# A change to a kernel

A Trainium2 kernel in Tile for eight cores. Each change is traced through the code before it is run; then its result is given, and at the end why.

## The inputs

From the reference program:

~~~python
D_MODEL = 1024
BATCH = 1
SEQ = 512
DEPTH = 1
CHUNK = 64
EPS = 1e-6
GMLP_BLOCK = 128
GMLP_GROUPS = 4
GMLP_GROUP_DIM = 128
GMLP_WIDTH = GMLP_GROUPS * GMLP_GROUP_DIM
HG_HEADS = 8
HG_DK = 128
HG_DV = D_MODEL // HG_HEADS
HG_WIDTH = HG_HEADS * HG_DK
HG_VWIDTH = HG_HEADS * HG_DV
N_BRANCH = 2
D_FF = 4 * D_MODEL
IN_SPLITS = (GMLP_WIDTH, GMLP_WIDTH, HG_WIDTH, HG_WIDTH, HG_VWIDTH, HG_VWIDTH, D_MODEL, D_MODEL)
IN_COLS = sum(IN_SPLITS)
kernel_name = "hybrid_gmlp_hgrn2_gated_trunk"
_drawn_inputs = setup_float32
def setup_float32(seed: int = 0) -> dict:
    key = jax.random.key(0)
    ks = jax.random.split(key, 16)
    n = jax.random.normal
    f32 = jnp.float32
    return {
        "x": n(ks[0], (BATCH, SEQ, D_MODEL), f32),
        "w_in": n(ks[1], (DEPTH, D_MODEL, IN_COLS), f32) * D_MODEL ** -0.5,
        "gmlp_ln_g": 1.0 + 0.05 * n(ks[2], (DEPTH, GMLP_WIDTH), f32),
        "gmlp_ln_b": 0.02 * n(ks[3], (DEPTH, GMLP_WIDTH), f32),
        "gmlp_ws": n(ks[4], (DEPTH, GMLP_GROUPS, GMLP_BLOCK, GMLP_BLOCK), f32) * GMLP_BLOCK ** -0.5,
        "gmlp_bs": 1.0 + 0.05 * n(ks[5], (DEPTH, GMLP_GROUPS, GMLP_BLOCK), f32),
        "w_up_a": n(ks[6], (DEPTH, GMLP_WIDTH, D_MODEL), f32) * GMLP_WIDTH ** -0.5,
        "hg_lb": 0.5 * n(ks[7], (DEPTH, HG_WIDTH), f32),
        "hg_norm_g": 1.0 + 0.05 * n(ks[8], (DEPTH, HG_DV), f32),
        "w_up_b": n(ks[9], (DEPTH, HG_VWIDTH, D_MODEL), f32) * HG_VWIDTH ** -0.5,
        "w_out": n(ks[10], (DEPTH, D_MODEL, D_MODEL), f32) * D_MODEL ** -0.5,
        "norm_mix": 1.0 + 0.05 * n(ks[11], (DEPTH, D_MODEL), f32),
        "norm_ffn": 1.0 + 0.05 * n(ks[12], (DEPTH, D_MODEL), f32),
        "w_ff1": n(ks[13], (DEPTH, D_MODEL, D_FF), f32) * D_MODEL ** -0.5,
        "w_ff2": n(ks[14], (DEPTH, D_FF, D_MODEL), f32) * (0.5 * D_FF ** -0.5),
        "final_norm": 1.0 + 0.05 * n(ks[15], (D_MODEL,), f32),
    }
def setup_float32(seed=0):
    import zlib
    import numpy as np
    out = dict(_drawn_inputs(seed))
    spreads = {}
    factors = {'gmlp_ln_g': 4.155,
     'gmlp_ln_b': 22.903,
     'gmlp_bs': 3.518,
     'hg_norm_g': 3.74,
     'norm_ffn': 3.98}
    for name, (base, spread) in spreads.items():
        noise = np.random.default_rng([zlib.crc32(name.encode()), seed]).standard_normal(out[name].shape)
        drawn = base * np.exp(spread * noise) if base else spread * noise
        out[name] = __import__('jax').numpy.asarray(drawn.astype(out[name].dtype))
    for name, factor in factors.items():
        out[name] = (out[name] * factor).astype(out[name].dtype)
    return out
def setup_inputs():
    return {k: jnp.asarray(v).astype(jnp.bfloat16) for k, v in setup_float32(0).items()}
~~~

## The kernel

This version passes the check below.

~~~python
import numpy as np
import ml_dtypes
from concourse import mybir
import concourse.bass as bass
BF = mybir.dt.bfloat16
F32 = mybir.dt.float32
AF = mybir.ActivationFunctionType
AL = mybir.AluOpType
ALL = ("core_a", "core_b", "hbm")
EPS = 1e-6
def input_shard_spec():
    return {
        "w_ff1": (None, None, ALL),
        "w_ff2": (None, ALL, None),
        "gmlp_ws": (None, ("core_a", "core_b"), None, None),
        "gmlp_bs": (None, ("core_a", "core_b"), None),
        "gmlp_ln_g": (None, ALL),
        "gmlp_ln_b": (None, ALL),
    }
def _consts():
    p = np.arange(128)
    ident = np.eye(128, dtype=np.float32)
    quad = (p[:, None] % 16 == p[None, :64] % 16).astype(np.float32)
    s = np.arange(32)[:, None]
    t = np.arange(32)[None, :]
    ms = [(s == t)]
    for b in (1, 2, 4, 8, 16):
        ms.append((s // (2 * b) == t // (2 * b)) & (s % (2 * b) < b) & (t % (2 * b) >= b))
    masks = np.tile(np.concatenate([m.astype(np.float32) for m in ms], axis=1), (4, 1))
    c = np.arange(32)
    sel = [(p[:, None] % 16 + 16 * i == c[None, :]).astype(np.float32) for i in range(2)]
    ex = (p[:, None] == c[None, :] // 16).astype(np.float32)
    cb = np.concatenate([ident, masks] + sel + [ex], axis=1).astype(ml_dtypes.bfloat16)
    cf = np.concatenate([ident, quad], axis=1)
    return cb, cf
def kernel(tc, ins, outs):
    nc = tc.nc
    G8 = [list(range(8))]
    cb_np, cf_np = _consts()
    cb_d = nc.inline_tensor(cb_np, name="constb")
    cf_d = nc.inline_tensor(cf_np, name="constf")
    win = ins["w_in"][0].rearrange("(k p) c -> p k c", p=128)
    xin = ins["x"][0]
    PE, DVE, ACT, POOL = (mybir.EngineType.PE, mybir.EngineType.DVE, mybir.EngineType.Activation,
                          mybir.EngineType.Pool)
    def after(inst, other):
        tc.add_manual_dep(inst.ins, other.ins.name,
                          mybir.DependencyInfo(mybir.DependencyClass.Sync, mybir.DependencyReason.DATA),
                          reason="paced load")
    sb = tc.sbuf_pool(name="sb", bufs=1)
    pool = sb.__enter__()
    T = lambda shape, dt, name: pool.tile(shape, dt, name=name)
    x = T([128, 4, 1024], BF, "x")
    for j in range(4):
        nc.sync.dma_start(out=x[:, j, :], in_=xin[128 * j:128 * j + 128, :])
    cb = T([128, 128 + 192 + 96], BF, "cb")
    nc.sync.dma_start(out=cb[:], in_=cb_d[:, :])
    pid = nc.sync.partition_id()
    vecs = T([18, 128], BF, "vecs")
    wf = T([128, 8, 128], BF, "wf")
    nc.sync.dma_start(out=wf[:], in_=win[:, :, bass.ds(pid * 128 + 2048, 128)])
    wq = T([128, 8, 128], BF, "wq")
    nc.sync.dma_start(out=wq[:], in_=win[:, :, bass.ds(pid * 128 + 1024, 128)])
    wuv = T([128, 8, 128], BF, "wuv")
    nc.sync.dma_start(out=wuv[:, :, 0:64], in_=win[:, :, bass.ds(pid * 64, 64)])
    nc.sync.dma_start(out=wuv[:, :, 64:128], in_=win[:, :, bass.ds(pid * 64 + 512, 64)])
    wi = T([128, 8, 128], BF, "wi")
    nc.sync.dma_start(out=wi[:], in_=win[:, :, bass.ds(pid * 128 + 3072, 128)])
    ws = T([128, 128], BF, "ws")
    lnr = T([1, 128], BF, "lnr")
    wo_ = T([128, 8, 128], BF, "wo_")
    nc.sync.dma_start(out=wo_[:], in_=win[:, :, bass.ds(pid * 128 + 4096, 128)])
    wg = T([128, 8, 256], BF, "wg")
    lg = nc.sync.dma_start(out=wg[:], in_=win[:, :, bass.ds(pid * 256 + 5120, 256)])
    fin = T([2, 2, 256], BF, "fin")
    cf = T([128, 192], F32, "cf")
    xo = T([64, 1024], BF, "xo")
    big = []
    def load(out, in_):
        i = nc.sync.dma_start(out=out, in_=in_)
        if len(big) >= 2:
            after(i, big[-2])
        big.append(i)
        return i
    load(xo[:], xin[bass.ds(pid * 64, 64), :])
    wua = T([128, 4, 1024], BF, "wua")
    uav = ins["w_up_a"][0].rearrange("(p a) m -> p a m", a=4)
    for i in range(2):
        load(wua[:, 2 * i:2 * i + 2, :], uav[:, 2 * i:2 * i + 2, :])
    wub = T([128, 8, 1024], BF, "wub")
    for i in range(4):
        load(wub[:, 2 * i:2 * i + 2, :],
             ins["w_up_b"][0, 256 * i:256 * i + 256, :].rearrange("(k p) c -> p k c", p=128))
    wout = T([128, 8, 1024], BF, "wout")
    lwo = [load(wout[:, 2 * i:2 * i + 2, :],
                ins["w_out"][0, 256 * i:256 * i + 256, :].rearrange("(k p) c -> p k c", p=128))
           for i in range(4)]
    wf1 = T([128, 8, 512], BF, "wf1")
    lw1 = [load(wf1[:, 4 * i:4 * i + 4, :],
                ins["w_ff1"][0, 512 * i:512 * i + 512, :].rearrange("(k p) c -> p k c", p=128))
           for i in range(2)]
    wf2 = T([128, 4, 1024], BF, "wf2")
    lw2 = [load(wf2[:, 2 * i:2 * i + 2, :],
                ins["w_ff2"][0, 256 * i:256 * i + 256, :].rearrange("(k p) c -> p k c", p=128))
           for i in range(2)]
    identb = cb[:, 0:128]
    masks = cb[:, 128:320].rearrange("p (l t) -> p l t", l=6)
    identf = cf[:, 0:128]
    quadf = cf[0:64, 128:192]
    ex2 = cb[0:2, 384:416]
    sel = [cb[:, 320:352], cb[:, 352:384]]
    st = T([128, 24], F32, "st")
    sta = T([128, 8, 24], F32, "sta")
    gt = T([128, 2, 8, 64], BF, "gt")
    gr = T([128, 8, 2, 64], BF, "gr")
    gm = T([64, 8, 64], BF, "gm")
    gmr = T([128, 4, 64], BF, "gmr")
    ob = T([128, 8, 64], BF, "ob")
    obr = T([128, 8, 64], BF, "obr")
    xs2 = [T([128, 2, 64], BF, f"xs2_{i}") for i in range(4)]
    xr2 = [T([128, 8, 2, 64], BF, f"xr2_{i}") for i in range(4)]
    xs = T([128, 4, 1024], BF, "xs")
    f2s = [xs[:, i, :] for i in range(4)]
    f2r = [T([128, 1024], BF, f"f2r_{i}") for i in range(4)]
    fo = [T([64, 256], BF, f"fo_{i}") for i in range(4)]
    fr = [T([64, 8, 256], BF, f"fr_{i}") for i in range(4)]
    SC = T([128, 4, 512], BF, "SC")
    warm = T([128, 512], BF, "warm")
    nc.vector.memset(warm[:], 0.0)
    epst = T([128, 1], F32, "epst")
    nc.vector.memset(epst[:], EPS)
    mh = T([128, 4], F32, "mh")
    nc.vector.memset(mh[:], -0.5)
    ones1 = T([1, 128], BF, "ones1")
    nc.vector.memset(ones1[:], 1.0)
    scd = SC[:].rearrange("p a (c t) -> p (a c) t", t=128)[:, 0:16:5, :]
    nc.vector.memset(scd, 0.0)
    ccm = tc.collective(replica_groups=G8, sems=16,
                        shared_outs=[t[:] for t in (sta, gr, gmr, obr, *xr2, *f2r, *fr)])
    cc = ccm.__enter__()
    def send(i, dst, src, **kw):
        inc = cc.remote_dma_broadcast_einops(dst[:], src[:], remote_sem=cc.sems[i], **kw)
        cc.wait_inc(cc.sems[i], inc, acquire=[dst[:]])
        return cc.last_trigger
    with tc.psum_pool(name="psA", bufs=1) as ps:
        ssx = T([128, 4, 2], F32, "ssx")
        rsx = T([128, 4], F32, "rsx")
        junk = T([128, 2, 1024], BF, "junk")
        hT = T([128, 8, 512], BF, "hT")
        vec = T([128, 18], F32, "vec")
        vmix = T([128, 8], F32, "vmix")
        def sq_act(j, c0, c1):
            nc.scalar.activation(junk[:, 0, c0:c1], x[:, j, c0:c1], AF.Square, accum_out=ssx[:, j, 0:1])
        def sq_dve(j, c0, c1, o):
            nc.vector.scalar_tensor_tensor(junk[:, 1, c0:c1], x[:, j, c0:c1], 1.0, x[:, j, c0:c1], AL.mult, AL.mult,
                                           accum_out=ssx[:, j, o:o + 1])
        def rstd(j, both):
            if both:
                nc.vector.scalar_tensor_tensor(rsx[:, j:j + 1], ssx[:, j, 0:1], 1024 * EPS, ssx[:, j, 1:2],
                                               AL.add, AL.add)
            else:
                nc.vector.tensor_scalar(rsx[:, j:j + 1], ssx[:, j, 0:1], 1024 * EPS, None, AL.add)
            nc.gpsimd.tensor_tensor(rsx[:, j:j + 1], rsx[:, j:j + 1], mh[:, 0:1], op=AL.pow)
        def scale(j):
            nc.vector.tensor_scalar(xs[:, j, :], x[:, j, :], rsx[:, j:j + 1], None, AL.mult)
        sig1 = T([1, 1], F32, "sig1")
        with tc.manual_schedule(engines={PE, DVE, ACT, POOL}):
            nc.scalar.activation(sig1[:], mh[0:1, 0:1], AF.Sigmoid)
            nc.gpsimd.dma_start(out=vecs[0:8, :], in_=ins["norm_mix"][0].rearrange("(k p) -> k p", p=128))
            nc.gpsimd.dma_start(out=vecs[8:16, :], in_=ins["norm_ffn"][0].rearrange("(k p) -> k p", p=128))
            nc.gpsimd.dma_start(out=vecs[16:17, :], in_=ins["hg_norm_g"][:, :])
            nc.gpsimd.dma_start(out=vecs[17:18, :], in_=ins["gmlp_bs"][0])
            wp = ps.tile([128, 512], F32, name="wp", tag="mm", bufs=3)
            for i in range(14):
                nc.tensor.matmul(wp[:], warm[:, 0:128], warm[:], start=True, stop=True)
            sq_act(0, 0, 1024)
            sq_dve(1, 512, 1024, 1)
            rstd(0, False)
            sq_act(1, 0, 512)
            sq_act(2, 0, 640)
            sq_dve(2, 640, 1024, 1)
            rstd(1, True)
            scale(0)
            sq_act(3, 0, 640)
            rstd(2, True)
            sq_dve(3, 640, 1024, 1)
            rstd(3, True)
            scale(1)
            scale(2)
            vp = ps.tile([128, 18], BF, name="vp", tag="sc", bufs=3)
            nc.tensor.transpose(vp[:], vecs[:], identb[0:18, 0:18])
            nc.vector.tensor_copy(vec[:], vp[:])
            nc.vector.tensor_scalar(vmix[:], vec[:, 0:8], 32.0, None, AL.mult)
            scale(3)
            for h in range(2):
                for k0, k1, eng, tag in ((0, 3, "a", ("tp", "mm")[h]), (3, 7, "v", ("tp", "mm")[h]), (7, 8, "v", "sc")):
                    tp = ps.tile([128, k1 - k0, 256], BF, name="tp", tag=tag, bufs=2 if tag == "tp" else 3)
                    for k in range(k0, k1):
                        for jj in range(2):
                            j = 2 * h + jj
                            nc.tensor.transpose(tp[:, k - k0, 128 * jj:128 * jj + 128],
                                                xs[:, j, 128 * k:128 * k + 128], identb)
                    for k in range(k0, k1):
                        dst = hT[:, k, 256 * h:256 * h + 256]
                        if eng == "a":
                            nc.scalar.activation(dst, tp[:, k - k0, :], AF.Copy, scale=vmix[:, k:k + 1])
                        else:
                            nc.vector.tensor_scalar(dst, tp[:, k - k0, :], vmix[:, k:k + 1], None, AL.mult)
            nc.gpsimd.dma_start(out=ws[:], in_=ins["gmlp_ws"][0, 0])
            nc.gpsimd.dma_start(out=lnr[:, 0:64], in_=ins["gmlp_ln_g"][:, :])
            nc.gpsimd.dma_start(out=lnr[:, 64:128], in_=ins["gmlp_ln_b"][:, :])
            nc.gpsimd.dma_start(out=fin[:], in_=ins["final_norm"][:].rearrange("(j g c) -> g j c", j=2, g=2))
            nc.gpsimd.dma_start(out=cf[:], in_=cf_d[:, :])
        def proj_col(w, c0, name):
            p = ps.tile([128, 512], F32, name=name, tag="mm", bufs=3)
            for i, k in enumerate((0, 3, 1, 4, 2, 5, 6, 7)):
                nc.tensor.matmul(p[:], w[:, k, c0:c0 + 128], hT[:, k, :], start=(i == 0), stop=(i == 7))
            return p
        fills = []
        done = {}
        def queue_rows(w, name, post):
            box = {}
            def mm(j, k):
                if not box:
                    box[0] = ps.tile([128, 4, 128], F32, name=name, tag="mm", bufs=3)
                nc.tensor.matmul(box[0][:, j, :], hT[:, k, 128 * j:128 * j + 128], w[:, k, :],
                                 start=(k == 0), stop=(k == 7))
                if j == 3 and k == 7:
                    post(box[0])
            for j in range(4):
                for k in range(8):
                    fills.append((mm, j, k))
        def fill(n):
            for _ in range(min(n, len(fills))):
                mm, j, k = fills.pop(0)
                mm(j, k)
        er = T([128, 4, 128], F32, "er")
        g2 = T([128, 4, 128], F32, "g2")
        dq = []
        def pop(n=1):
            for _ in range(min(n, len(dq))):
                dq.pop(0)()
        def post_uv(puv):
            nc.scalar.activation(er[:], puv[:], AF.Erf, scale=0.7071067811865476)
            def gelu(sl):
                nc.vector.scalar_tensor_tensor(g2[:, :, sl], er[:, :, sl], 1.0, puv[:, :, sl], AL.add, AL.mult)
            def bn(j):
                nc.vector.bn_stats(st[:, 6 * j:6 * j + 6], g2[:, j, 64:128])
            dq.append(lambda: None)
            dq.append(lambda: gelu(slice(64, 128)))
            dq.append(lambda: (bn(0), bn(1)))
            dq.append(lambda: (bn(2), bn(3), send(0, sta, st, repeat="R p f -> S p R f")))
            dq.append(lambda: gelu(slice(0, 64)))
        V = T([128, 4, 128], BF, "V")
        def post_i(pi):
            nc.scalar.copy(V[:], pi[:])
        so = T([128, 4, 128], F32, "so")
        szo = T([128, 4, 128], BF, "szo")
        zo_box = []
        def post_o(po_):
            nc.scalar.activation(so[:], po_[:], AF.Sigmoid)
            zo_box.append(po_)
        queue_rows(wuv, "puv", post_uv)
        queue_rows(wi, "pi", post_i)
        queue_rows(wo_, "po_", post_o)
        ms = tc.manual_schedule(engines={PE, DVE, ACT})
        ms.__enter__()
        f = T([128, 512], F32, "f")
        Pk = T([128, 512], BF, "Pk")
        for h in range(2):
            sl = slice(256 * h, 256 * h + 256)
            pf = ps.tile([128, 256], F32, name=f"pf{h}", tag="mm", bufs=3)
            for i, k in enumerate((0, 3, 1, 4, 2, 5, 6, 7)):
                nc.tensor.matmul(pf[:], wf[:, k, :], hT[:, k, sl], start=(i == 0), stop=(i == 7))
            nc.scalar.activation(f[:, sl], pf[:], AF.Sigmoid)
            nc.scalar.activation(Pk[:, sl], pf[:], AF.Sigmoid, scale=-1.0)
        tots = [f]
        for b in (1, 2, 4, 8, 16, 32, 64):
            n = 512 // (2 * b)
            t2 = T([128, n], F32, f"tot{b}")
            tv = tots[-1][:].rearrange("p (n h) -> p n h", h=2)
            nc.vector.tensor_tensor(t2[:], tv[:, :, 0], tv[:, :, 1], op=AL.mult)
            tots.append(t2)
        pq = proj_col(wq, 0, "pq")
        sq = T([128, 512], F32, "sq")
        q0 = T([128, 512], BF, "q0")
        Pq = T([128, 512], BF, "Pq")
        for h in range(2):
            sl = slice(256 * h, 256 * h + 256)
            nc.scalar.activation(sq[:, sl], pq[:, sl], AF.Sigmoid)
        def q0_half(h):
            sl = slice(256 * h, 256 * h + 256)
            nc.vector.tensor_tensor(q0[:, sl], pq[:, sl], sq[:, sl], op=AL.mult)
        def pq_half(h):
            sl = slice(256 * h, 256 * h + 256)
            nc.vector.tensor_tensor(Pq[:, sl], q0[:, sl], f[:, sl], op=AL.mult)
        SA = ps.tile([128, 3, 4, 32], F32, name="SA", tag="sc", bufs=3)
        SB = ps.tile([128, 3, 4, 32], F32, name="SB", tag="sc", bufs=3)
        MM = T([128, 6, 4, 32], BF, "MM")
        def small(S, l, Q, h):
            for i in range(8 * h, 8 * h + 8):
                j, r = divmod(i, 4)
                nc.tensor.matmul(S[32 * r:32 * r + 32, l, j, :], Pk[:, 32 * i:32 * i + 32], Q[:, 32 * i:32 * i + 32],
                                 start=True, stop=True)
        def update(b, h):
            n = 256 // (2 * b)
            sl = slice(256 * h, 256 * h + 256)
            tv = tots[b.bit_length() - 1][:].rearrange("p (n h) -> p n h", h=2)[:, n * h:n * h + n]
            q4 = Pq[:, sl].rearrange("p (n h b) -> p n h b", h=2, b=b)
            k4 = Pk[:, sl].rearrange("p (n h b) -> p n h b", h=2, b=b)
            if b == 64 and h == 1:
                for i in range(2):
                    nc.scalar.activation(k4[:, i, 0, :], k4[:, i, 0, :], AF.Copy, scale=tv[:, i, 1:2])
            else:
                eng = nc.gpsimd if h == 1 else nc.vector
                eng.tensor_tensor(k4[:, :, 0, :], k4[:, :, 0, :], tv[:, :, 1:2].broadcast_to([128, n, b]), op=AL.mult)
            nc.vector.tensor_tensor(q4[:, :, 1, :], q4[:, :, 1, :], tv[:, :, 0:1].broadcast_to([128, n, b]), op=AL.mult)
        def prep(i):
            if i == 0:
                wsp = ps.tile([128, 128], BF, name="wsp", tag="tp", bufs=2)
                nc.tensor.transpose(wsp[:], ws[:], identb)
                nc.scalar.copy(wsT[:], wsp[:])
                nc.gpsimd.memset(wsT[64:128, 0:64], 0.0)
            elif i == 1:
                lnp = ps.tile([128, 128], F32, name="lnp", tag="tp", bufs=2)
                nc.tensor.matmul(lnp[:], ones1[:], lnr[:], start=True, stop=True)
                nc.scalar.copy(lnb[:], lnp[:])
            elif i == 2:
                pxo = ps.tile([128, 8, 64], BF, name="pxo", tag="tp", bufs=2)
                for k in range(8):
                    nc.tensor.transpose(pxo[:, k, :], xo[:, 128 * k:128 * k + 128], identb[0:64, 0:64])
                nc.scalar.copy(xoT[:], pxo[:])
            else:
                pfn = ps.tile([64, 256], F32, name="pfn", tag="tp", bufs=2)
                for g in range(2):
                    nc.tensor.matmul(pfn[32 * g:32 * g + 32, :], ex2, fin[:, g, :],
                                     start=True, stop=True, tile_position=(0, 32 * g))
                nc.scalar.copy(finb[:], pfn[:])
        wsT = T([128, 128], BF, "wsT")
        lnb = T([128, 128], F32, "lnb")
        xoT = T([128, 8, 64], F32, "xoT")
        finb = T([64, 256], F32, "finb")
        mb = masks.unsqueeze(2).broadcast_to([128, 6, 4, 32])
        q0_half(0)
        pq_half(0)
        fill(18)
        small(SA, 0, q0, 0)
        q0_half(1)
        fill(6)
        for l, b in enumerate((1, 2, 4, 8, 16)):
            for h in range(2):
                if l == 0 and h == 1:
                    small(SA, 0, q0, 1)
                    pq_half(1)
                    fill(5)
                S, li = (SA, l + 1) if l < 2 else (SB, l - 2)
                small(S, li, Pq, h)
                update(b, h)
                fill(5 if l < 2 else 4)
                pop()
            if l >= 1:
                prep(l - 1)
            if l == 1:
                dq.append(lambda: nc.vector.tensor_tensor(MM[:, 0:3], SA[:], mb[:, 0:3], op=AL.mult))
        O1 = ps.tile([128, 4, 128], F32, name="O1", tag="sc", bufs=3)
        for h2 in range(2):
            for m in range(4 * h2, 4 * h2 + 4):
                j, h = divmod(m, 2)
                nc.tensor.matmul(O1[64 * h:64 * h + 32, j, 64 * h + 32:64 * h + 64], Pk[:, 64 * m:64 * m + 32],
                                 Pq[:, 64 * m + 32:64 * m + 64], start=True, stop=True)
            update(32, h2)
            fill(4)
            pop()
        pop(9)
        mv = T([128, 4, 2], F32, "mv")
        for j in range(4):
            nc.vector.bn_aggr(mv[:, j, :], sta[:, :, 6 * j:6 * j + 6])
        rl = T([128, 4], F32, "rl")
        nc.vector.tensor_scalar(rl[:], mv[:, :, 1], 4 * EPS, None, AL.add)
        nc.gpsimd.tensor_tensor(rl[:], rl[:], mh[:], op=AL.pow)
        O1b = ps.tile([128, 4, 64], F32, name="O1b", tag="sc", bufs=3)
        for h2 in range(2):
            for j in range(2 * h2, 2 * h2 + 2):
                nc.tensor.matmul(O1b[0:64, j, :], Pk[:, 128 * j:128 * j + 64], Pq[:, 128 * j + 64:128 * j + 128],
                                 start=True, stop=True)
            update(64, h2)
            fill(4)
        nc.vector.tensor_tensor(MM[:, 3:6], SB[:], mb[:, 3:6], op=AL.mult)
        for h in range(2):
            dst = scd[64 * h:64 * h + 32, :, 64 * h + 32:64 * h + 64]
            nc.scalar.copy(dst, O1[64 * h:64 * h + 32, :, 64 * h + 32:64 * h + 64])
        nc.scalar.copy(scd[0:64, :, 64:128], O1b[0:64])
        O3 = ps.tile([128, 2, 128], F32, name="O3", tag="tp", bufs=2)
        for p2 in range(2):
            nc.tensor.matmul(O3[:, p2, :], Pk[:, 256 * p2:256 * p2 + 128], Pq[:, 256 * p2 + 128:256 * p2 + 256],
                             start=True, stop=True)
        nc.vector.tensor_scalar(Pk[:, 0:128], Pk[:, 0:128], tots[7][:, 1:2], None, AL.mult)
        nc.vector.tensor_scalar(Pq[:, 384:512], Pq[:, 384:512], tots[7][:, 2:3], None, AL.mult)
        M3 = ps.tile([128, 4, 32], F32, name="M3", tag="tp", bufs=2)
        for l in range(6):
            nc.tensor.matmul(M3[:], identb, MM[:, l], start=(l == 0), stop=(l == 5))
        nc.scalar.copy(SC[:, 0, 128:256], O3[:, 0, :])
        nc.scalar.copy(SC[:, 2, 384:512], O3[:, 1, :])
        fill(4)
        O2 = ps.tile([128, 2, 256], F32, name="O2", tag="sc", bufs=3)
        for s2 in range(2):
            nc.tensor.matmul(O2[:, s2, :], Pk[:, 128 * s2:128 * s2 + 128], Pq[:, 256:512], start=True, stop=True)
        for r in range(4):
            nc.vector.tensor_copy(scd[32 * r:32 * r + 32, :, 32 * r:32 * r + 32], M3[32 * r:32 * r + 32])
        nc.scalar.copy(SC[:, 0:2, 256:512], O2[:])
        fill(96)
        po = [ps.tile([128, 2, 128], F32, name=f"po{h}", tag="mm", bufs=3) for h in range(2)]
        oss = T([128, 4], F32, "oss")
        ors = T([128, 4], F32, "ors")
        jo = junk[:, 0, 0:512].rearrange("p (j f) -> p j f", j=4)
        on = T([128, 4, 128], BF, "on")
        def o_mm(h):
            for j in range(2 * h, 2 * h + 2):
                for s in range(j + 1):
                    nc.tensor.matmul(po[h][:, j % 2, :], SC[:, s, 128 * j:128 * j + 128], V[:, s, :],
                                     start=(s == 0), stop=(s == j))
            for j in range(2 * h, 2 * h + 2):
                nc.scalar.activation(jo[:, j, :], po[h][:, j % 2, :], AF.Square, accum_out=oss[:, j:j + 1])
        def o_rs(h):
            sl = slice(2 * h, 2 * h + 2)
            nc.vector.tensor_scalar(ors[:, sl], oss[:, sl], 1.0 / 128, EPS, AL.mult, AL.add)
            nc.gpsimd.tensor_tensor(ors[:, sl], ors[:, sl], mh[:, sl], op=AL.pow)
        def o_on(h):
            for j in range(2 * h, 2 * h + 2):
                nc.vector.scalar_tensor_tensor(on[:, j, :], po[h][:, j % 2, :], ors[:, j:j + 1], szo[:, j, :],
                                               AL.mult, AL.mult)
        def o_tr(h):
            pot = ps.tile([128, 256], BF, name="pot", tag="tp", bufs=2)
            for j in range(2):
                nc.tensor.transpose(pot[:, 128 * j:128 * j + 128], on[:, 2 * h + j, :], identb)
            return nc.vector.tensor_scalar(ob[:, 4 * h:4 * h + 4].rearrange("p s f -> p (s f)"),
                                           pot[:], vec[:, 16:17], None, AL.mult)
        def gate(p, i, k0, k1):
            for k in range(k0, k1):
                nc.tensor.matmul(p[:], wg[:, k, 128 * i:128 * i + 128], hT[:, k, :], start=(k == 0), stop=(k == 7))
        vn = T([128, 4, 64], F32, "vn")
        vh = T([128, 4, 64], BF, "vh")
        pg0 = ps.tile([128, 512], F32, name="pg0", tag="sc", bufs=3)
        pg1 = ps.tile([128, 512], F32, name="pg1", tag="sc", bufs=3)
        for j in range(4):
            nc.vector.tensor_scalar(vn[:, j, :], g2[:, j, 64:128], mv[:, j, 0:1], rl[:, j:j + 1], AL.subtract, AL.mult)
        nc.vector.tensor_tensor(szo[:], zo_box[0][:], so[:], op=AL.mult)
        o_mm(0)
        o_rs(0)
        o_mm(1)
        o_rs(1)
        nc.vector.tensor_tensor(vn[:], vn[:], lnb[:, 0:64].unsqueeze(1).broadcast_to([128, 4, 64]), op=AL.mult)
        nc.vector.tensor_tensor(vh[:], vn[:], lnb[:, 64:128].unsqueeze(1).broadcast_to([128, 4, 64]), op=AL.add)
        o_on(0)
        o_on(1)
        gate(pg0, 0, 0, 8)
        nc.scalar.activation(gt[:, 0].rearrange("p s f -> p (s f)"), pg0[:], AF.Sigmoid)
        pm = ps.tile([128, 4, 64], F32, name="pm", tag="mm", bufs=3)
        nc.tensor.matmul(pm[:], wsT[:], vh[:], start=True, stop=True)
        o_tr(0)
        gate(pg1, 1, 0, 1)
        ob_last = o_tr(1)
        send(3, obr, ob, rearrange="R p S f -> S p R f")
        gmx = T([128, 4, 64], BF, "gmx")
        nc.vector.scalar_tensor_tensor(gmx[:], pm[:], vec[:, 17:18], g2[:, :, 0:64], AL.add, AL.mult)
        gate(pg1, 1, 1, 5)
        pgt = ps.tile([64, 512], BF, name="pgt", tag="tp", bufs=2)
        for j in range(4):
            nc.tensor.transpose(pgt[:, 128 * j:128 * j + 128], gmx[:, j, :], identb)
        nc.scalar.activation(gm[:].rearrange("p s f -> p (s f)"), pgt[:], AF.Copy, scale=0.5)
        send(2, gmr, gm, rearrange="R (b a) S f -> S (R b) a f", sizes=dict(a=4, b=16))
        gate(pg1, 1, 5, 8)
        g_last = nc.scalar.activation(gt[:, 1].rearrange("p s f -> p (s f)"), pg1[:], AF.Sigmoid)
        send(1, gr, gt, rearrange="R p i S f -> S p R i f")
        ms.__exit__(None, None, None)
    after(lwo[3], ob_last)
    after(lw1[0], g_last)
    ms = tc.manual_schedule(engines={PE, DVE, ACT, POOL})
    ms.__enter__()
    with tc.psum_pool(name="psB", bufs=1, reuse_waits="tile") as ps:
        grv = gr[:].rearrange("p r i f -> p (r i) f")
        mB = T([128, 8, 64], F32, "mB")
        mA = T([128, 8, 64], F32, "mA")
        mix = T([128, 8, 64], BF, "mix")
        for hh in range(2):
            yb = ps.tile([128, 4, 64], F32, name="yb", tag="y", bufs=3)
            for mm in range(4):
                m = 4 * hh + mm
                for k in range(8):
                    nc.tensor.matmul(yb[:, mm, :], wub[:, k, 128 * m:128 * m + 128], obr[:, k, :],
                                     start=(k == 0), stop=(k == 7))
            sl = slice(4 * hh, 4 * hh + 4)
            nc.vector.tensor_tensor(mB[:, sl], yb[:], grv[:, 8 + 4 * hh:12 + 4 * hh, :], op=AL.mult)
        for hh in range(2):
            ya = ps.tile([128, 4, 64], F32, name="ya", tag=("y", "m")[hh], bufs=(3, 1)[hh])
            for mm in range(4):
                m = 4 * hh + mm
                for a in range(4):
                    nc.tensor.matmul(ya[:, mm, :], wua[:, a, 128 * m:128 * m + 128], gmr[:, a, :],
                                     start=(a == 0), stop=(a == 3))
            sl = slice(4 * hh, 4 * hh + 4)
            nc.vector.tensor_tensor(mA[:, sl], ya[:], grv[:, 4 * hh:4 * hh + 4, :], op=AL.mult)
            nc.vector.tensor_tensor(mix[:, sl], mB[:, sl], mA[:, sl], op=AL.add)
        x2T = T([128, 2, 2, 4, 2, 16], F32, "x2T")
        px = [ps.tile([128, 2, 64], F32, name=f"px{i}", tag=f"h{i}", bufs=1) for i in range(4)]
        for kh in range(2):
            for qq in range(4):
                for mm in range(2):
                    m = 2 * qq + mm
                    for k in range(4 * kh, 4 * kh + 4):
                        nc.tensor.matmul(px[qq][:, mm, :], wout[:, k, 128 * m:128 * m + 128], mix[:, k, :],
                                         start=(kh == 0 and mm == 0 and k == 0), stop=(k == 7),
                                         skip_group_check=True)
                if kh == 1:
                    nc.vector.tensor_tensor(xs2[qq][:], px[qq][:], xoT[:, 2 * qq:2 * qq + 2], op=AL.add)
                    trig_x = send((4, 5, 14, 15)[qq], xr2[qq], xs2[qq], repeat="R p m f -> S p R m f")
        for i in lw2:
            after(i, trig_x)
        for k in range(4):
            nc.vector.tensor_scalar(wf1[:, k, :], wf1[:, k, :], vec[:, 8 + k:9 + k], None, AL.mult)
        x2h = T([128, 2, 2, 4, 2, 16], BF, "x2h")
        x2l = T([128, 2, 2, 4, 2, 16], BF, "x2l")
        for qq in range(4):
            v = lambda ap: ap.rearrange("p c (q b) -> p c q b", b=16)
            ix = (slice(None), qq // 2, slice(None), slice(None), qq % 2)
            nc.vector.tensor_tensor(x2T[ix], v(px[qq][:]), v(xoT[:, 2 * qq:2 * qq + 2]), op=AL.add)
        nc.gpsimd.tensor_copy(x2h[:], x2T[:])
        nc.gpsimd.tensor_tensor(x2l[:], x2T[:], x2h[:], op=AL.subtract)
        for k in range(4, 8):
            if k < 6:
                nc.vector.tensor_scalar(wf1[:, k, :], wf1[:, k, :], vec[:, 8 + k:9 + k], None, AL.mult)
            else:
                nc.scalar.activation(wf1[:, k, :], wf1[:, k, :], AF.Copy, scale=vec[:, 8 + k:9 + k])
        ph = [ps.tile([128, 512], F32, name=f"ph{i}", tag=f"h{i}", bufs=1) for i in range(3)]
        ph3 = [ps.tile([128, 256], F32, name=f"ph3{i}", tag=("h3", "y")[i], bufs=(1, 3)[i]) for i in range(2)]
        hid = T([128, 4, 512], BF, "hid")
        a2 = T([64, 4], F32, "a2")
        rlb = [T([128, 512], F32, f"rl{i}") for i in range(2)]
        def relu2(i, p, sl):
            rl1 = rlb[i % 2]
            nc.scalar.activation(rl1[:, sl], p[:], AF.Relu)
            nc.vector.tensor_tensor(hid[:, i, sl], rl1[:, sl], p[:], op=AL.mult)
        for ks in ((0, 1), (2, 3), (4, 5, 6, 7)):
            mv2 = {k: xr2[k // 2][:, :, k % 2, :].rearrange("p R (q r) -> p q R r", q=4) for k in ks}
            for i in range(3):
                for k in ks:
                    nc.tensor.matmul(ph[i][:], wf1[:, k, 128 * i:128 * i + 128], mv2[k],
                                     start=(k == 0), stop=(k == 7))
                if ks[-1] == 7:
                    relu2(i, ph[i], slice(0, 512))
            for c in range(2):
                for k in ks:
                    nc.tensor.matmul(ph3[c][:], wf1[:, k, 384:512], mv2[k][:, 2 * c:2 * c + 2],
                                     start=(k == 0), stop=(k == 7))
                if ks[-1] == 7:
                    relu2(3, ph3[c], slice(256 * c, 256 * c + 256))
        x2r = T([64, 4, 256], F32, "x2r")
        j2 = T([64, 4, 256], BF, "j2")
        ss2 = T([64, 4], F32, "ss2")
        pxr = [ps.tile([64, 2, 256], F32, name=f"pxr{i}", tag="y", bufs=3) for i in range(2)]
        for q in range(4):
            for c in range(2):
                for i, src in enumerate((x2h, x2l)):
                    for g in range(2):
                        nc.tensor.matmul(pxr[q // 2][32 * g:32 * g + 32, q % 2, 128 * c:128 * c + 128],
                                         src[:, g, c, q].rearrange("p g b -> p (g b)"), identb,
                                         start=(i == 0), stop=(i == 1), tile_position=(0, 32 * g))
        for h in range(2):
            nc.scalar.copy(x2r[:, 2 * h:2 * h + 2], pxr[h][:])
        for q in range(4):
            nc.scalar.activation(j2[:, q], x2r[:, q], AF.Square, accum_out=ss2[:, q:q + 1])
        ov = outs[0][0].flatten().rearrange("(R q p c) -> q p R c", R=8, q=4, p=64)
        x3 = T([64, 4, 256], F32, "x3")
        ss3 = T([64, 4], F32, "ss3")
        r3 = T([64, 4], F32, "r3")
        j3 = T([64, 256], BF, "j3")
        p2s = {}
        def ffn2(q, k0, k1):
            if k0 == 0:
                p2s[q] = [ps.tile([128, 512], F32, name="p2", tag=f"h{2 * (q % 2) + c}", bufs=1) for c in range(2)]
            for k in range(k0, k1):
                for c in range(2):
                    nc.tensor.matmul(p2s[q][c][:], hid[:, k, 128 * q:128 * q + 128], wf2[:, k, 512 * c:512 * c + 512],
                                     start=(k == 0), stop=(k == 3))
            if k1 == 4:
                nc.scalar.copy(f2s[q][:, 0:512], p2s[q][0][:])
                nc.vector.tensor_copy(f2s[q][:, 512:1024], p2s[q][1][:])
                send(6 + q, f2r[q], f2s[q], rearrange="R (S b) f -> S (R b) f", sizes=dict(b=16))
        def gather(q):
            pr = ps.tile([64, 256], F32, name="pr", tag="y", bufs=3)
            for i in range(2):
                for g in range(2):
                    c0 = 512 * g + 256 * i
                    nc.tensor.matmul(pr[32 * g:32 * g + 32, :], sel[i], f2r[q][:, c0:c0 + 256],
                                     start=(i == 0), stop=(i == 1), tile_position=(0, 32 * g))
            nc.vector.scalar_tensor_tensor(x3[:, q], pr[:], a2[:, q:q + 1], x2r[:, q], AL.mult, AL.add)
            nc.scalar.activation(j3[:], x3[:, q], AF.Square, accum_out=ss3[:, q:q + 1])
        def finish(q):
            pss3 = ps.tile([64, 1], F32, name="pss3", tag="m", bufs=1)
            nc.tensor.matmul(pss3[:], quadf, ss3[:, q:q + 1], start=True, stop=True)
            nc.scalar.activation(r3[:, q:q + 1], pss3[:], AF.Sqrt, bias=epst[0:64, :], scale=1.0 / 1024)
            nc.vector.reciprocal(r3[:, q:q + 1], r3[:, q:q + 1])
            nc.vector.scalar_tensor_tensor(fo[q][:], x3[:, q], r3[:, q:q + 1], finb[:], AL.mult, AL.mult)
            send(10 + q, fr[q], fo[q], repeat="R (g r) f -> S (r g) R f", sizes=dict(g=4))
            nc.sync.dma_start(out=ov[q], in_=fr[q][:])
        ffn2(0, 0, 4)
        pss = ps.tile([64, 4], F32, name="pss", tag="m", bufs=1)
        nc.tensor.matmul(pss[:], quadf, ss2[:], start=True, stop=True)
        nc.vector.tensor_scalar(a2[:], pss[:], 1.0 / 1024, EPS, AL.mult, AL.add)
        nc.vector.reciprocal(a2[:], a2[:])
        nc.scalar.activation(sig1[:], epst[0:1, :], AF.Sqrt)
        ffn2(1, 0, 4)
        for q in (2, 3):
            ffn2(q, 0, 2)
            gather(q - 2)
            ffn2(q, 2, 4)
            finish(q - 2)
        gather(2)
        gather(3)
        finish(3)
        finish(2)
    ms.__exit__(None, None, None)
    ccm.__exit__(None, None, None)
    sb.__exit__(None, None, None)
~~~

## The check

Each version is built for the chip and then run in the instruction-level simulator with its race detector on. The run must end, and the outputs must be finite and agree with the reference within bounds. A version can fail by a data race, a semaphore race, a deadlock, NaN or inf, wrong values, a read of memory that it has not written, or a refusal by the build. The simulator fills memory that was never written with NaN and refuses most reads of bytes that still belong to an earlier tile. Tile gives a tile its slot at its first write; tiles of one tag take their slots in the order in which the code first writes them, while other ready work may be reordered; a deadlock over slots is found when the kernel is built. The race detector takes semaphore waits and drains, with what follows from them, as order. Queue order serves between TensorE's matmuls and transposes, except in the row-tile case below; on another engine it does not order a compute instruction's write after an earlier compute instruction's read, whatever the distance. It also counts as data races, when nothing orders them, two engines on one PSUM bank and 32-partition quadrant, reads included; two matmuls from different row tiles of one tiling mode into one bank and quadrant; and two Pool instructions in which different Q7 cores both read or both write the same 16 partitions, the cores being counted from each operand's start partition. A wait on an engine's compute instruction covers its earlier compute instructions. Most reads of SBUF or PSUM bytes last written under another tensor's name are refused, padding included.

## Change 1, to the kernel above

~~~diff
--- before.py
+++ after.py
@@ -2,6 +2,7 @@
 import ml_dtypes
 from concourse import mybir
 import concourse.bass as bass
+from concourse.libnrt import PhysicalAddress, get_dma_mask_from_physical, logical_to_physical_core_id
 BF = mybir.dt.bfloat16
 F32 = mybir.dt.float32
 AF = mybir.ActivationFunctionType
@@ -20,19 +21,17 @@
 def _consts():
     p = np.arange(128)
     ident = np.eye(128, dtype=np.float32)
-    quad = (p[:, None] % 16 == p[None, :64] % 16).astype(np.float32)
+    quad = (p[:, None] % 64 // 4 == p[None, :] % 64 // 4).astype(np.float32)
     s = np.arange(32)[:, None]
     t = np.arange(32)[None, :]
     ms = [(s == t)]
     for b in (1, 2, 4, 8, 16):
         ms.append((s // (2 * b) == t // (2 * b)) & (s % (2 * b) < b) & (t % (2 * b) >= b))
     masks = np.tile(np.concatenate([m.astype(np.float32) for m in ms], axis=1), (4, 1))
-    c = np.arange(32)
-    sel = [(p[:, None] % 16 + 16 * i == c[None, :]).astype(np.float32) for i in range(2)]
-    ex = (p[:, None] == c[None, :] // 16).astype(np.float32)
+    sel = [(p[:, None] % 16 * 4 + m // 2 + 64 * (m % 2) == p[None, :]).astype(np.float32) for m in range(8)]
+    ex = (p[:, None] == p[None, :] % 4 * 2 + p[None, :] // 64).astype(np.float32)
     cb = np.concatenate([ident, masks] + sel + [ex], axis=1).astype(ml_dtypes.bfloat16)
-    cf = np.concatenate([ident, quad], axis=1)
-    return cb, cf
+    return cb, quad
 def kernel(tc, ins, outs):
     nc = tc.nc
     G8 = [list(range(8))]
@@ -53,7 +52,7 @@
     x = T([128, 4, 1024], BF, "x")
     for j in range(4):
         nc.sync.dma_start(out=x[:, j, :], in_=xin[128 * j:128 * j + 128, :])
-    cb = T([128, 128 + 192 + 96], BF, "cb")
+    cb = T([128, 128 + 192 + 1152], BF, "cb")
     nc.sync.dma_start(out=cb[:], in_=cb_d[:, :])
     pid = nc.sync.partition_id()
     vecs = T([18, 128], BF, "vecs")
@@ -72,8 +71,8 @@
     nc.sync.dma_start(out=wo_[:], in_=win[:, :, bass.ds(pid * 128 + 4096, 128)])
     wg = T([128, 8, 256], BF, "wg")
     lg = nc.sync.dma_start(out=wg[:], in_=win[:, :, bass.ds(pid * 256 + 5120, 256)])
-    fin = T([2, 2, 256], BF, "fin")
-    cf = T([128, 192], F32, "cf")
+    fin = T([8, 128], BF, "fin")
+    cf = T([128, 128], F32, "cf")
     xo = T([64, 1024], BF, "xo")
     big = []
     def load(out, in_):
@@ -105,10 +104,9 @@
            for i in range(2)]
     identb = cb[:, 0:128]
     masks = cb[:, 128:320].rearrange("p (l t) -> p l t", l=6)
-    identf = cf[:, 0:128]
-    quadf = cf[0:64, 128:192]
-    ex2 = cb[0:2, 384:416]
-    sel = [cb[:, 320:352], cb[:, 352:384]]
+    quadf = cf[:]
+    ex8 = cb[0:8, 1344:1472]
+    sel = [cb[:, 320 + 128 * m:448 + 128 * m] for m in range(8)]
     st = T([128, 24], F32, "st")
     sta = T([128, 8, 24], F32, "sta")
     gt = T([128, 2, 8, 64], BF, "gt")
@@ -122,7 +120,7 @@
     xs = T([128, 4, 1024], BF, "xs")
     f2s = [xs[:, i, :] for i in range(4)]
     f2r = [T([128, 1024], BF, f"f2r_{i}") for i in range(4)]
-    fo = [T([64, 256], BF, f"fo_{i}") for i in range(4)]
+    fo = [T([128, 128], BF, f"fo_{i}") for i in range(4)]
     fr = [T([64, 8, 256], BF, f"fr_{i}") for i in range(4)]
     SC = T([128, 4, 512], BF, "SC")
     warm = T([128, 512], BF, "warm")
@@ -209,7 +207,7 @@
             nc.gpsimd.dma_start(out=ws[:], in_=ins["gmlp_ws"][0, 0])
             nc.gpsimd.dma_start(out=lnr[:, 0:64], in_=ins["gmlp_ln_g"][:, :])
             nc.gpsimd.dma_start(out=lnr[:, 64:128], in_=ins["gmlp_ln_b"][:, :])
-            nc.gpsimd.dma_start(out=fin[:], in_=ins["final_norm"][:].rearrange("(j g c) -> g j c", j=2, g=2))
+            nc.gpsimd.dma_start(out=fin[:], in_=ins["final_norm"][:].rearrange("(g c) -> g c", g=8))
             nc.gpsimd.dma_start(out=cf[:], in_=cf_d[:, :])
         def proj_col(w, c0, name):
             p = ps.tile([128, 512], F32, name=name, tag="mm", bufs=3)
@@ -331,15 +329,13 @@
                     nc.tensor.transpose(pxo[:, k, :], xo[:, 128 * k:128 * k + 128], identb[0:64, 0:64])
                 nc.scalar.copy(xoT[:], pxo[:])
             else:
-                pfn = ps.tile([64, 256], F32, name="pfn", tag="tp", bufs=2)
-                for g in range(2):
-                    nc.tensor.matmul(pfn[32 * g:32 * g + 32, :], ex2, fin[:, g, :],
-                                     start=True, stop=True, tile_position=(0, 32 * g))
+                pfn = ps.tile([128, 128], F32, name="pfn", tag="tp", bufs=2)
+                nc.tensor.matmul(pfn[:], ex8, fin[:], start=True, stop=True)
                 nc.scalar.copy(finb[:], pfn[:])
         wsT = T([128, 128], BF, "wsT")
         lnb = T([128, 128], F32, "lnb")
         xoT = T([128, 8, 64], F32, "xoT")
-        finb = T([64, 256], F32, "finb")
+        finb = T([128, 128], F32, "finb")
         mb = masks.unsqueeze(2).broadcast_to([128, 6, 4, 32])
         q0_half(0)
         pq_half(0)
@@ -501,7 +497,7 @@
             sl = slice(4 * hh, 4 * hh + 4)
             nc.vector.tensor_tensor(mA[:, sl], ya[:], grv[:, 4 * hh:4 * hh + 4, :], op=AL.mult)
             nc.vector.tensor_tensor(mix[:, sl], mB[:, sl], mA[:, sl], op=AL.add)
-        x2T = T([128, 2, 2, 4, 2, 16], F32, "x2T")
+        x2T = T([128, 4, 2, 16, 4], F32, "x2T")
         px = [ps.tile([128, 2, 64], F32, name=f"px{i}", tag=f"h{i}", bufs=1) for i in range(4)]
         for kh in range(2):
             for qq in range(4):
@@ -518,14 +514,16 @@
             after(i, trig_x)
         for k in range(4):
             nc.vector.tensor_scalar(wf1[:, k, :], wf1[:, k, :], vec[:, 8 + k:9 + k], None, AL.mult)
-        x2h = T([128, 2, 2, 4, 2, 16], BF, "x2h")
-        x2l = T([128, 2, 2, 4, 2, 16], BF, "x2l")
+        x2h = T([128, 4, 2, 16, 4], BF, "x2h")
+        x2l = T([128, 4, 2, 16, 4], BF, "x2l")
         for qq in range(4):
-            v = lambda ap: ap.rearrange("p c (q b) -> p c q b", b=16)
-            ix = (slice(None), qq // 2, slice(None), slice(None), qq % 2)
+            v = lambda ap: ap.rearrange("p c (q b) -> p q c b", b=16)
+            ix = (slice(None), slice(None), slice(None), slice(None), qq)
             nc.vector.tensor_tensor(x2T[ix], v(px[qq][:]), v(xoT[:, 2 * qq:2 * qq + 2]), op=AL.add)
         nc.gpsimd.tensor_copy(x2h[:], x2T[:])
         nc.gpsimd.tensor_tensor(x2l[:], x2T[:], x2h[:], op=AL.subtract)
+        for t in fr:
+            nc.gpsimd.memset(t[:], 0.0)
         for k in range(4, 8):
             if k < 6:
                 nc.vector.tensor_scalar(wf1[:, k, :], wf1[:, k, :], vec[:, 8 + k:9 + k], None, AL.mult)
@@ -534,7 +532,7 @@
         ph = [ps.tile([128, 512], F32, name=f"ph{i}", tag=f"h{i}", bufs=1) for i in range(3)]
         ph3 = [ps.tile([128, 256], F32, name=f"ph3{i}", tag=("h3", "y")[i], bufs=(1, 3)[i]) for i in range(2)]
         hid = T([128, 4, 512], BF, "hid")
-        a2 = T([64, 4], F32, "a2")
+        a2 = T([128, 4], F32, "a2")
         rlb = [T([128, 512], F32, f"rl{i}") for i in range(2)]
         def relu2(i, p, sl):
             rl1 = rlb[i % 2]
@@ -554,26 +552,22 @@
                                      start=(k == 0), stop=(k == 7))
                 if ks[-1] == 7:
                     relu2(3, ph3[c], slice(256 * c, 256 * c + 256))
-        x2r = T([64, 4, 256], F32, "x2r")
-        j2 = T([64, 4, 256], BF, "j2")
-        ss2 = T([64, 4], F32, "ss2")
-        pxr = [ps.tile([64, 2, 256], F32, name=f"pxr{i}", tag="y", bufs=3) for i in range(2)]
+        x2r = T([128, 4, 128], F32, "x2r")
+        j2 = T([128, 4, 128], BF, "j2")
+        ss2 = T([128, 4], F32, "ss2")
+        pxr = ps.tile([128, 4, 128], F32, name="pxr", tag="y", bufs=3)
         for q in range(4):
-            for c in range(2):
-                for i, src in enumerate((x2h, x2l)):
-                    for g in range(2):
-                        nc.tensor.matmul(pxr[q // 2][32 * g:32 * g + 32, q % 2, 128 * c:128 * c + 128],
-                                         src[:, g, c, q].rearrange("p g b -> p (g b)"), identb,
-                                         start=(i == 0), stop=(i == 1), tile_position=(0, 32 * g))
-        for h in range(2):
-            nc.scalar.copy(x2r[:, 2 * h:2 * h + 2], pxr[h][:])
+            for i, src in enumerate((x2h, x2l)):
+                nc.tensor.matmul(pxr[:, q], src[:, q].rearrange("p c b g -> p (c b g)"), identb,
+                                 start=(i == 0), stop=(i == 1))
+        nc.scalar.copy(x2r[:], pxr[:])
         for q in range(4):
             nc.scalar.activation(j2[:, q], x2r[:, q], AF.Square, accum_out=ss2[:, q:q + 1])
         ov = outs[0][0].flatten().rearrange("(R q p c) -> q p R c", R=8, q=4, p=64)
-        x3 = T([64, 4, 256], F32, "x3")
-        ss3 = T([64, 4], F32, "ss3")
-        r3 = T([64, 4], F32, "r3")
-        j3 = T([64, 256], BF, "j3")
+        x3 = T([128, 4, 128], F32, "x3")
+        ss3 = T([128, 4], F32, "ss3")
+        r3 = T([128, 4], F32, "r3")
+        j3 = T([128, 128], BF, "j3")
         p2s = {}
         def ffn2(q, k0, k1):
             if k0 == 0:
@@ -587,38 +581,55 @@
                 nc.vector.tensor_copy(f2s[q][:, 512:1024], p2s[q][1][:])
                 send(6 + q, f2r[q], f2s[q], rearrange="R (S b) f -> S (R b) f", sizes=dict(b=16))
         def gather(q):
-            pr = ps.tile([64, 256], F32, name="pr", tag="y", bufs=3)
-            for i in range(2):
-                for g in range(2):
-                    c0 = 512 * g + 256 * i
-                    nc.tensor.matmul(pr[32 * g:32 * g + 32, :], sel[i], f2r[q][:, c0:c0 + 256],
-                                     start=(i == 0), stop=(i == 1), tile_position=(0, 32 * g))
+            pr = ps.tile([128, 128], F32, name="pr", tag="y", bufs=3)
+            for m in range(8):
+                nc.tensor.matmul(pr[:], sel[m], f2r[q][:, 128 * m:128 * m + 128], start=(m == 0), stop=(m == 7))
             nc.vector.scalar_tensor_tensor(x3[:, q], pr[:], a2[:, q:q + 1], x2r[:, q], AL.mult, AL.add)
             nc.scalar.activation(j3[:], x3[:, q], AF.Square, accum_out=ss3[:, q:q + 1])
         def finish(q):
-            pss3 = ps.tile([64, 1], F32, name="pss3", tag="m", bufs=1)
+            pss3 = ps.tile([128, 1], F32, name="pss3", tag="m", bufs=1)
             nc.tensor.matmul(pss3[:], quadf, ss3[:, q:q + 1], start=True, stop=True)
-            nc.scalar.activation(r3[:, q:q + 1], pss3[:], AF.Sqrt, bias=epst[0:64, :], scale=1.0 / 1024)
+            nc.scalar.activation(r3[:, q:q + 1], pss3[:], AF.Sqrt, bias=epst[:], scale=1.0 / 1024)
             nc.vector.reciprocal(r3[:, q:q + 1], r3[:, q:q + 1])
             nc.vector.scalar_tensor_tensor(fo[q][:], x3[:, q], r3[:, q:q + 1], finb[:], AL.mult, AL.mult)
-            send(10 + q, fr[q], fo[q], repeat="R (g r) f -> S (r g) R f", sizes=dict(g=4))
-            nc.sync.dma_start(out=ov[q], in_=fr[q][:])
         ffn2(0, 0, 4)
-        pss = ps.tile([64, 4], F32, name="pss", tag="m", bufs=1)
+        pss = ps.tile([128, 4], F32, name="pss", tag="m", bufs=1)
         nc.tensor.matmul(pss[:], quadf, ss2[:], start=True, stop=True)
         nc.vector.tensor_scalar(a2[:], pss[:], 1.0 / 1024, EPS, AL.mult, AL.add)
         nc.vector.reciprocal(a2[:], a2[:])
         nc.scalar.activation(sig1[:], epst[0:1, :], AF.Sqrt)
         ffn2(1, 0, 4)
+        def to_rank0(qs):
+            ms.__exit__(None, None, None)
+            for arm in tc.SwitchCoreId([POOL], n=128):
+                rank = arm.logical % 8
+                chip = [logical_to_physical_core_id(arm.logical - rank + r, arm.node_id_4) for r in range(8)]
+                to = PhysicalAddress.from_phys(chip[0], node_id=arm.node_id_4)
+                masks = [get_dma_mask_from_physical(src, chip[0]) for src in chip]
+                for q in qs:
+                    for h in range(2):
+                        cc.remote_dma(fr[q][:, rank, 128 * h:128 * h + 128], fo[q][64 * h:64 * h + 64, :],
+                                      remote_sem=cc.sems[10 + q], pid=to.pnc, routing_id=to.rid,
+                                      dma_engine_mask=masks[rank])
+                if rank == 0:
+                    for q in qs:
+                        cc.wait_inc(cc.sems[10 + q], 2 * sum(m.bit_count() for m in masks), acquire=[fr[q][:]])
+            for q in qs:
+                nc.sync.dma_start(out=ov[q], in_=fr[q][:])
+            m2 = tc.manual_schedule(engines={PE, DVE, ACT, POOL})
+            m2.__enter__()
+            return m2
         for q in (2, 3):
             ffn2(q, 0, 2)
             gather(q - 2)
             ffn2(q, 2, 4)
             finish(q - 2)
+            ms = to_rank0([q - 2])
         gather(2)
+        finish(2)
         gather(3)
         finish(3)
-        finish(2)
+        ms = to_rank0([2, 3])
     ms.__exit__(None, None, None)
     ccm.__exit__(None, None, None)
     sb.__exit__(None, None, None)
~~~

### Trace

1. The diff in order.
 - An import of address helpers.
 - `quad` becomes 128x128; `sel` becomes eight 128x128 maps, `ex` one map of 128 columns; `identf` goes.
 - `cb` widens to 1472 columns; `fin`, `cf`, `fo` and `finb` get new shapes, `fr` keeps its shape.
 - `pfn` becomes one matmul.
 - `x2T`, `x2h`, `x2l` become `[128, 4, 2, 16, 4]`.
 - Pool memsets the four `fr` tiles.
 - `x2r`, `j2`, `ss2`, `x3`, `ss3`, `r3`, `j3`, `a2` go to 128 partitions; `pxr` is one tile of tag `y`.
 - `gather` runs eight matmuls; `finish` loses its send and store.
 - `to_rank0` does remote DMAs into `fr` on `sems[10 + q]`, a wait on rank 0, and the stores.

2. Space. `cb` grows by 2112 bytes a partition. `x2r` and `x3` fall from 4096 to 2048 each, `j2` from 2048 to 1024, `fo` by 256 four times, `finb` by 512, `fin` by 768, `cf` by 256. The net is a shrink, so no sum is needed.

3. Constants. The columns of `cb` are 128 + 192 + 8·128 + 128 = 1472. `sel[m]` starts at 320 + 128m; m=7 ends at 1344, where `ex8` begins and ends at 1472. `cf` is `[128, 128]` float32 and receives `quad` whole. Every column read is loaded by the two DMAs.

4. Does the new residual layout agree with itself? `x2T[p, q, c, b, g]` is filled by four `qq` with g=`qq`, c in 0..1 and token 16q+b, so all 512 elements are written before Pool copies them. `src[:, q]` flattened gives column c·64 + b·4 + g. The matmul against `identb` puts that column on the output partition. Partition 0 is c=0, b=0, g=0; partition 70 is c=1, b=1, g=2; partition 127 is c=1, b=15, g=3. The channel block is 2g+c. The map agrees with the `px` blocks m=2·qq+mm.

5. `ex` selects row `p % 4 * 2 + p // 64` = 2g+c, and `fin` row g8 holds channels 128·g8 onward, so `finb` matches. `sel[m]` takes source partition (R, b) to column 4b + m//2 + 64(m%2). For m=5, b=1 that is 4+2+64=70, the partition of step 4. Summing over R occurs in the contraction over 128 partitions, as required for the partial FFN sums. `quad` joins partitions with equal `p % 64 // 4` = b, which is eight partitions of 128 channels, 1024 in all; the 1/1024 factors still hold.

6. Output mapping. `fr[q][:, rank, 128h:128h+128]` takes `fo[q][64h:64h+64]`, whose partition is 4b+g and whose channel is 128(2g+h). In `ov[q]`, offset p·256 + c with p=4b+g and c=128h gives channel 256g + 128h of token b. These are equal, so rank 0's stored values are in the right places.

7. PSUM. `pxr` is 4·128·4 = 2048 bytes, one bank. Each `start=True` clears the bank's bits, but the group of the preceding q is already closed, and the Trainium skill says only bits are cleared, not data. Fewer tag `y` tiles are asked for than before, and `pr` rotates in code order after `pxr`. The row-tile form with `tile_position` has gone, so all matmuls are full tiles in issue order. The DVE operand in `scalar_tensor_tensor` has one PSUM tensor input, `pr`.

8. Names. `to_rank0` reads `ms` from the enclosing scope and assigns `m2`, not `ms`; `ms = to_rank0(...)` rebinds the outer name. At the call `ms` is the open manual schedule, so exit and re-entry pair up. Four stores of `ov[q]` appear: calls with [0], [1] and [2, 3].

9. Semaphore counts. For each q every rank issues two DMAs, h=0 and 1, with `masks[rank]`. If each adds one per engine of the mask, rank 0 receives 2·Σ popcount, exactly what `cc.wait_inc` names. Each q has its own semaphore, so one q's arrivals cannot fill another's count. Only rank 0 is a target and only rank 0 waits. The rate of increment per mask bit lies in the library, not in the printed lines.

10. Deadlock? Rank 0's Pool stops in the arm for q=0 until all ranks have sent. Each rank sends after `finish(0)`, which needs `f2r[0]`; rank 0's `send(6)` was issued long before. By then `send(8)` has also been issued on each core, in the same order everywhere. For q=1, `send(9)` precedes in the same manner. No core's sends for an arm wait for something that rank 0 issues after that arm, so no cycle forms.

11. Can the memset on rank 0 meet another rank's write into `fr`? `nc.gpsimd.memset(t[:], 0.0)` follows `x2l` on Pool, and a remote write of rank r for q=0 needs `f2s[0]` from rank 0. That send is after the memset in Pool code order, behind ffn1, but no printed wait on rank 0 names the memset between them: `pxr` waits for `x2l`, which precedes it. The Trainium skill says consecutive Pool instructions are not a barrier between Q7 cores. Whether the send's trigger completes after earlier Pool work is decided in unseen `cc` code. For q=1 to 3, rank 0's arms and sends lie further on. This remains a possible race, not a certain one.

12. Who reads unwritten bytes? On ranks 1 to 7, `fr` receives nothing remotely, and the store reads it whole; the memset covers all 2048 columns of 64 partitions, so the read is of zeros. On rank 0 all eight R slots and both h halves get written before the store, under the wait with `acquire=[fr[q][:]]`.

13. Ranks 1 to 7 therefore store zeros in their output. Does the check compare every core's copy? The printed lines name no output sharding and do not settle it. The explicit zero fill and rank-0 gather fit a single collected copy; if all copies are compared, the values are wrong.

14. Weighing. Layouts, sums, banks, counts and progress all close. The open points are the memset against remote writes (possible race) and the zeros on the other cores (wrong values if compared). Neither is certain on the printed lines. The riskiest new access is the remote write into `fr[q]` on rank 0; `send(6 + q, ...)` after the memset in Pool order is what places it later. The forecast leans to a pass, with modest confidence.

Verdict before the run: it passes the check (chance of passing: 60 in 100).

### Result

The version failed with a data race.

~~~text
concourse.bass_interp.WorkerRaceCondition: Worker process crashed during simulation: 1 (exit code 1)
Worker 1 raised bass_rust.RaceCondition: Multi-core race on fr_0_170: prior op issued by core 0, current op issued by core 0 (detected on core 0)
WRITE(fr_0_170) without proper synchronization with prior op WRITE(fr_0_170) which is core 0 Pool instruction #31, but this WRITE is only synchronized with core 0 Pool instructions through #30.
Prior Instruction I-965 :  PL Memset out=[dt.bfloat16@fr_0_170_set:[[2048, 64], [1, 2048]]] mode=Const constant=0  update:S[Pool_88]++1 layer=timed_kernel
Current Instruction I-1126 :  PL RemoteDMAHostgenTriggerAnt wait:S[monotonic_255]>=R[Pool_monotonic_255_cnt] out=[dt.bfloat16@fr_0_170_set:[[2048, 64], [1, 128]]] in=[dt.bfloat16@fo_0_166_set:[[128, 64], [1, 128]]] local_sem_update=SyncUpdate(sync_type='semaphore', id=117, ant_name='DMAHOSTGEN0_88', update_mode='sem-add-imm', update_value=16, update_reg=None) dma_engine_masks=[65535] alu_ops=[0] n_srcs=[1] n_dsts=[1] dst_core_ids=[4] dst_routing_ids=[0] dst_write_sems=[111] dst_write_sem_names=['collective_10_88'] src_core_ids=[256] src_read_sems=[256] src_read_sem_names=['']  layer=timed_kern [cut]
Prior Instruction Traceback:
File "kernel.py", line 526, in kernel
nc.gpsimd.memset(t[:], 0.0)
Current Instruction Traceback:
File "kernel.py", line 627, in kernel
ms = to_rank0([q - 2])
File "kernel.py", line 611, in to_rank0
cc.remote_dma(fr[q][:, rank, 128 * h:128 * h + 128], fo[q][64 * h:64 * h + 64, :],
~~~

## Trying a fix

Step 11 found it: Pool #31, the memset of `fr_0`, is unordered before core 0's own `RemoteDMAHostgenTriggerAnt`, which covers Pool through #30, likely `x2l`. All four memsets must precede `x2h` and `x2l`; the `pxr` wait then covers them before any rank's write.

~~~diff
--- before.py
+++ after.py
@@ -521,8 +521,8 @@
             ix = (slice(None), slice(None), slice(None), slice(None), qq)
             nc.vector.tensor_tensor(x2T[ix], v(px[qq][:]), v(xoT[:, 2 * qq:2 * qq + 2]), op=AL.add)
+        for t in fr:
+            nc.gpsimd.memset(t[:], 0.0)
         nc.gpsimd.tensor_copy(x2h[:], x2T[:])
         nc.gpsimd.tensor_tensor(x2l[:], x2T[:], x2h[:], op=AL.subtract)
-        for t in fr:
-            nc.gpsimd.memset(t[:], 0.0)
         for k in range(4, 8):
             if k < 6:
~~~

TensorE waits for `x2l` before the `pxr` matmuls, so its later `ffn2(0)` matmuls, the copies into `f2s[0]` and rank 0's send follow the memsets too; peers write only after receiving `f2r[0]`. Counts, sizes and PSUM use stay the same. The first fault may have hidden a wrong increment total on `sems[10 + q]`, or a comparison of the zeros on ranks 1 to 7. The ordering itself looks firm, which favours a pass. Chance of passing: 80 in 100.

The patched version passed the check.

The run confirms that order on `x2l` covers the memsets, and that the counts on `sems[10 + q]` and the zeros stored on ranks 1 to 7 pass; the patched version was not run on a chip. The patch cures the fault, but `x2h` and `x2l` now queue behind four fills. "All four memsets must precede `x2h` and `x2l`" is too strong: between the two, ahead of `x2l`, the same wait would cover them.

## Why change 1 failed

The deciding rule comes from the check: semaphore waits and drains, with what follows from them, count as order; standing later on Pool does not. Before the change nothing on the core filled `fr`, so the incoming sends had no earlier local write to follow. Why the builder added no wait for the memset is not printed.

On a chip the memset is issued before the whole of ffn2, its exchange and `finish(0)`, so only the checker objects; no chip run shows it.

The trace in hindsight. Step 11 asked about the right two accesses but only for "another rank's write". It never tried rank 0's own arm, where `rank` is 0 and the destination is its own `fr`. It left the order to "unseen `cc` code". Step 14 then took `send(6 + q, ...)` "after the memset in Pool order" as the line that places the write later, against the check's rule and step 11's own remark on Pool. Nothing reads the zeros before the stores, so no wait for the fills themselves arises on the way to the arm. That made the race the forecast.

Step 10 also errs: "Rank 0's Pool stops in the arm" is false, since `cc.wait_inc` by default executes nothing itself; later accesses to the acquired buffer wait for the count. Step 7 misnames the removed form, without effect on the result: `tile_position=(0, 32 * g)` names the column tile in which the output starts, with the row tile at 0, and not all remaining matmuls are full tiles, since `ex8` contracts only 8 partitions and `small` still writes 32 partitions at a time. Step 13's doubt about zeros on the other cores is answered by the patched version, which stores the same zeros and passes.

To carry over. When a fill is added to a buffer that a remote DMA later writes, include the core's own write to itself and name the semaphore wait or drain that covers the fill; being earlier on the Pool queue is not order for this checker.
